# A change to a kernel

A Trainium2 kernel in Tile. Each change is traced through the code before it is run; then its result is given, and at the end why.

## The inputs

From the reference program:

~~~python
D_MODEL = 2048
BATCH = 1
SEQ = 256
DEPTH = 2
N_A_LAYERS = DEPTH // 2
N_B_LAYERS = DEPTH - N_A_LAYERS
CHUNK = 128
A_WIDTH = D_MODEL
A_GROUPS = 8
A_GROUP_DIM = A_WIDTH // A_GROUPS
HEAD_DIM = 64
N_Q_HEADS = D_MODEL // HEAD_DIM
N_KV_HEADS = 4
Q_PER_KV = N_Q_HEADS // N_KV_HEADS
WINDOW = 128
ROPE_THETA = 10000.0
D_FF = 4 * D_MODEL
LN_EPS = 1e-5
DEEPNORM_ALPHA = (2.0 * DEPTH) ** 0.25
DEEPNORM_BETA = (8.0 * DEPTH) ** -0.25
kernel_name = "yoco_sgu_swa_sink_deepnorm_trunk"
_drawn_inputs = setup_inputs
def setup_inputs(seed: int = 0) -> dict:
    key = jax.random.key(seed)
    ks = jax.random.split(key, 20)
    f32 = jnp.float32
    def nrm(k, shape, scale):
        return jax.random.normal(k, shape, f32) * scale
    x = jax.random.normal(ks[0], (BATCH, SEQ, D_MODEL), f32)
    a_w_in = nrm(ks[1], (N_A_LAYERS, D_MODEL, 2 * A_WIDTH), D_MODEL ** -0.5)
    a_b_in = nrm(ks[2], (N_A_LAYERS, 2 * A_WIDTH), 0.02)
    a_ln_v_g = 1.0 + nrm(ks[3], (N_A_LAYERS, A_WIDTH), 0.02)
    a_ln_v_b = nrm(ks[4], (N_A_LAYERS, A_WIDTH), 0.02)
    a_w_s = nrm(ks[5], (N_A_LAYERS, A_GROUPS, CHUNK, CHUNK), CHUNK ** -0.5)
    a_b_s = 1.0 + nrm(ks[6], (N_A_LAYERS, A_GROUPS, CHUNK), 0.1)
    a_w_out = nrm(ks[7], (N_A_LAYERS, A_WIDTH, D_MODEL), DEEPNORM_BETA * A_WIDTH ** -0.5)
    w_k = nrm(ks[8], (D_MODEL, N_KV_HEADS * HEAD_DIM), D_MODEL ** -0.5)
    w_v = nrm(ks[9], (D_MODEL, N_KV_HEADS * HEAD_DIM), DEEPNORM_BETA * D_MODEL ** -0.5)
    kv_w = jnp.concatenate([w_k, w_v], axis=-1)
    kv_b = nrm(ks[10], (2 * N_KV_HEADS * HEAD_DIM,), 0.02)
    b_w_q = nrm(ks[11], (N_B_LAYERS, D_MODEL, N_Q_HEADS * HEAD_DIM), D_MODEL ** -0.5)
    b_b_q = nrm(ks[12], (N_B_LAYERS, N_Q_HEADS * HEAD_DIM), 0.02)
    b_sinks = nrm(ks[13], (N_B_LAYERS, N_Q_HEADS), 1.0)
    b_w_o = nrm(ks[14], (N_B_LAYERS, N_Q_HEADS * HEAD_DIM, D_MODEL),
                DEEPNORM_BETA * (N_Q_HEADS * HEAD_DIM) ** -0.5)
    mlp_w_up = nrm(ks[15], (DEPTH, D_MODEL, D_FF), DEEPNORM_BETA * D_MODEL ** -0.5)
    mlp_w_down = nrm(ks[16], (DEPTH, D_FF, D_MODEL), DEEPNORM_BETA * D_FF ** -0.5)
    ln_g = 1.0 + nrm(ks[17], (DEPTH, 2, D_MODEL), 0.02)
    ln_b = nrm(ks[18], (DEPTH, 2, D_MODEL), 0.02)
    return {"x": x, "a_w_in": a_w_in, "a_b_in": a_b_in, "a_ln_v_g": a_ln_v_g,
            "a_ln_v_b": a_ln_v_b, "a_w_s": a_w_s, "a_b_s": a_b_s, "a_w_out": a_w_out,
            "kv_w": kv_w, "kv_b": kv_b, "b_w_q": b_w_q, "b_b_q": b_b_q,
            "b_sinks": b_sinks, "b_w_o": b_w_o, "mlp_w_up": mlp_w_up,
            "mlp_w_down": mlp_w_down, "ln_g": ln_g, "ln_b": ln_b}
def setup_inputs(seed=0):
    import zlib
    import numpy as np
    out = dict(_drawn_inputs(seed))
    spreads = {}
    factors = {'a_b_in': 8.0,
     'a_ln_v_g': 31.234,
     'a_ln_v_b': 31.882,
     'kv_b': 7.821,
     'b_b_q': 64.0,
     'b_sinks': 8.0,
     'a_b_s': 3.63,
     'b_w_q': 2.919}
    for name, (base, spread) in spreads.items():
        noise = np.random.default_rng([zlib.crc32(name.encode()), seed]).standard_normal(out[name].shape)
        drawn = base * np.exp(spread * noise) if base else spread * noise
        out[name] = __import__('jax').numpy.asarray(drawn.astype(out[name].dtype))
    for name, factor in factors.items():
        out[name] = (out[name] * factor).astype(out[name].dtype)
    return out
~~~

## The kernel

This version passes the check below. Parts that the changes do not touch are left out, as marked.

~~~python
from contextlib import ExitStack
from functools import partial
import numpy as np
import concourse.bass as bass
import concourse.tile as tile
from concourse import mybir
from concourse._compat import with_exitstack
from concourse.masks import make_identity
F32 = mybir.dt.float32
F32R = mybir.dt.float32r
AF = mybir.ActivationFunctionType
ALU = mybir.AluOpType
AX = mybir.AxisListType
P = 128
S = 256
NT = S // P
D = 2048
NK = D // P
DFF = 4 * D
CHUNKS = ((1024, 1),) * 6 + ((2048, 0),)
HD = 64
NQH = D // HD
NKV = 4
QPK = NQH // NKV
NG = 8
ALPHA = 4.0 ** 0.25
EPS = 1e-5
NEG = -3.0e38
TILE = 1024
RAW = 4
SLOTS = 5
EXTRA_SLOTS = 4
STATIONARY = (0, 5, 4, 7, 6, 2, 3)
HELD = (0, 1, 2, 4)
POOL_EVERY = 2
SCORES = (3, 5, 7)
FLIPS = (7, 9, 11)
VALUES = (9, 11, 13)
TAIL_LEAD = 6
TAIL_TURNS = (11, 12, 13, 13)
HEAD_LEAD = 8
HEAD_TURNS = (5, 7, 7, 8)
KV_TURNS = (4, 5, 6, 7)
class Weights:
    def __init__(self, tc, pool, wide, tiles, homes, operands):
        self.tc, self.nc, self.pool, self.wide = tc, tc.nc, pool, wide
        self.tiles, self.homes, self.operands = tiles, homes, operands
        self.others, self.by_pool = [], ()
        self.later = []
        self.borrowed, self.borrowed_from = [], 0
        self.raw, self.parts, self.held = {}, {}, []
        self.n_raw = self.n_split = self.n_used = 0
        self.free = {"w": SLOTS, "extra": 0}
        self.free_raw = {"w": RAW, "wide": 4}
        self.pair = None
        self.extra, self.extra_end = None, 0
        self.in_order = False
    def lend(self, pool, end):
        self.extra, self.extra_end = pool, end
        self.free["extra"] = EXTRA_SLOTS
    def borrow(self, tile, first):
        self.borrowed, self.borrowed_from = [(tile[:, i, 0], tile[:, i, 1]) for i in range(4)], first
    def _place(self, n):
        if n >= self.borrowed_from and self.borrowed:
            return "borrowed", *self.borrowed.pop(0)
        for kind, pool, bufs in (("extra", self.extra, EXTRA_SLOTS), ("w", self.pool, SLOTS)):
            left = self.extra_end - n
            if self.free[kind] and (0 < left <= EXTRA_SLOTS or left > 2 * EXTRA_SLOTS
                                    if kind == "extra" else not 0 < left <= EXTRA_SLOTS):
                self.free[kind] -= 1
                return kind, *(pool.tile([P, TILE], F32R, tag=f"w_{part}", bufs=bufs, name=f"w_{part}")
                               for part in ("hi", "lo"))
        return None
    def ahead(self, n_split=None):
        nc = self.nc
        n_split = len(self.operands) if n_split is None else n_split
        while self.n_split < min(n_split, len(self.operands)):
            place = self._place(self.n_split)
            if place is None:
                break
            kind, hi, lo = place
            at, plus, ended = self.operands[self.n_split]
            self.load(max(at, plus or 0) + 1)
            raw = self.raw[at]
            if plus is not None:
                nc.vector.tensor_tensor(out=raw, in0=raw, in1=self.raw[plus], op=ALU.add)
            for s in self.pieces(self.n_split):
                nc.scalar.copy(out=hi[:, s], in_=raw[:, s])
                engine = nc.gpsimd if self.n_split in self.by_pool else nc.vector
                sub = engine.tensor_tensor(out=lo[:, s], in0=raw[:, s], in1=hi[:, s].bitcast(F32),
                                           op=ALU.subtract)
                if self.in_order:
                    self.tc.keep_in_program_order(sub)
            for n in ended:
                self.raw.pop(n)
                self.free_raw[self.homes[n]] += 1
            self.parts[self.n_split] = (hi, lo, kind)
            self.n_split += 1
    def pieces(self, n):
        return [slice(0, TILE // 2), slice(TILE // 2, TILE)] if n == 0 else [slice(0, TILE)]
    def load(self, n):
        while self.n_raw < min(n, len(self.tiles)):
            home = self.homes[self.n_raw]
            if not self.free_raw[home]:
                break
            if home == "wide" and self.pair is None and self.free_raw[home] < 2:
                break
            self.free_raw[home] -= 1
            if home == "w":
                raw = self.pool.tile([P, TILE], F32, tag="w_raw", bufs=RAW, name="w_raw")
            elif self.pair is None:
                self.pair = self.wide.tile([P, 2, TILE], F32, tag="wide", name="w_wide")
                raw = self.pair[:, 0]
            else:
                raw, self.pair = self.pair[:, 1], None
            for s in self.pieces(self.n_raw):
                self.dma(raw[:, s], self.tiles[self.n_raw][:, s])
            self.raw[self.n_raw] = raw
            self.n_raw += 1
            if self.others:
                self.dma(*self.others.pop(0))
    def dma(self, out, in_):
        self.tc.keep_in_program_order(self.nc.sync.dma_start(out=out, in_=in_))
    def get(self, ahead=None):
        n = self.n_used
        self.n_used += 1
        self.ahead(None if ahead is None else n + 1 + ahead)
        self.load(len(self.tiles))
        for stages in self.later:
            stages.pop(0)()
        self.later[:] = [stages for stages in self.later if stages]
        hi, lo, kind = self.parts.pop(n)
        self.held.append(kind)
        return hi, lo
    def release(self):
        kind = self.held.pop(0)
        if kind != "borrowed":
            self.free[kind] += 1
@with_exitstack
def trunk(ctx: ExitStack, tc: tile.TileContext, t, out):
    nc = tc.nc
    const = ctx.enter_context(tc.tile_pool(name="const", bufs=1))
    wpool = ctx.enter_context(tc.tile_pool(name="wpool", bufs=1))
    big = ctx.enter_context(tc.tile_pool(name="big", bufs=1))
    bc = ctx.enter_context(tc.tile_pool(name="bc", bufs=2))
    work = ctx.enter_context(tc.tile_pool(name="work", bufs=2))
    small = ctx.enter_context(tc.tile_pool(name="small", bufs=2))
    psum = ctx.enter_context(tc.tile_pool(name="psum", bufs=2, space=bass.MemoryType.PSUM))
    tiles, homes, operands = [], [], []
    ends = {}
    def add_tiles(new):
        for w in new:
            tiles.append(w)
            homes.append("w")
            operands.append((len(tiles) - 1, None, (len(tiles) - 1,)))
    def add_strassen(new, home):
        r = len(tiles)
        tiles.extend(new)
        homes.extend([home] * 4)
        operands.extend([(r, None, ()), (r, r + 1, ()), (r + 1, r + 2, (r + 1,)), (r + 2, None, ()),
                         (r, r + 2, (r + 2,)), (r + 3, None, ()), (r, r + 3, (r, r + 3))])
    def tiles_of(name):
        w = t[name]
        return [w[i] for i in range(w.shape[0])]
    for name in ("win_v", "win_u", "wout", "mlp0", "kv", "wq", "wo", "mlp1"):
        if name.startswith("mlp"):
            up, down = tiles_of("up" + name[3:]), tiles_of("down" + name[3:])
            for width, rounds in CHUNKS:
                n_up, n_down = width * D // (P * TILE), width // 256
                add_tiles(up[:n_up])
                del up[:n_up]
                for n in range(rounds):
                    for g in range(width // 512):
                        add_strassen(down[:4], ("w", "wide")[g % 2])
                        del down[:4]
                for n in range(2 * rounds, 4):
                    add_tiles(down[:n_down])
                    del down[:n_down]
        else:
            some = tiles_of(name)
            if name == "wo":
                some = some[0:6] + some[8:14] + some[6:8] + some[14:]
            add_tiles(some)
        ends[name] = len(operands)
    weights = Weights(tc, wpool, bc, tiles, homes, operands)
    weights.by_pool = range(ends["kv"] + 4, ends["wq"], POOL_EVERY)
    ident = const.tile([P, P], F32, name="ident")
    make_identity(nc, ident)
    half = const.tile([P, 1], F32, name="half")
    nc.gpsimd.memset(half, -0.5)
    warm = const.tile([P, 1], F32, name="warm")
    nc.scalar.activation(out=warm, in_=half, func=AF.Gelu)
    zeros = work.tile([P, 512], F32, tag="part", name="zeros")
    nc.vector.memset(zeros, 0.0)
    for n in range(2):
        ps = psum.tile([P, 512], F32, tag="aux", name="ps_w")
        nc.tensor.matmul(out=ps, lhsT=zeros[:, 0:P], rhs=zeros, start=True, stop=True)
    def load_wide(name):
        c = bc.tile([P, D], F32, tag="wide", name=f"b_{name}")
        for s in (slice(0, D // 2), slice(D // 2, D)):
            weights.others.append((c[:, s], t[name][:, s].partition_broadcast(P)))
        return c
    def split(dst_hi, dst_lo, src):
        nc.scalar.copy(out=dst_hi, in_=src)
        nc.vector.tensor_tensor(out=dst_lo, in0=src, in1=dst_hi.bitcast(F32), op=ALU.subtract)
    def by_halves(x):
        return lambda k, part, tok: x[:, k, part * S + tok * P:part * S + (tok + 1) * P]
    def by_pairs(x):
        return lambda k, part, tok: x[:, k // 2, part, k % 2 * NT + tok, :]
    def row_steps(stat, apart=False, nk=NK):
        if apart:
            ps = [psum.tile([P, 512], F32, tag="mm", name="ps_r") for tok in range(NT)]
        else:
            both = psum.tile([P, NT, 512], F32, tag="mm", name="ps_r")
            ps = [both[:, tok, :] for tok in range(NT)]
        def step(i, tok, hi, lo):
            for j in range(2):
                k = 2 * i + j
                wh, wl = hi[:, j * 512:(j + 1) * 512], lo[:, j * 512:(j + 1) * 512]
                xh, xl = (stat(k, part, tok) for part in range(2))
                first, last = k == 0, k == nk - 1
                nc.tensor.matmul(out=ps[tok], lhsT=xh, rhs=wh, start=first, stop=False)
                nc.tensor.matmul(out=ps[tok], lhsT=xh, rhs=wl, start=False, stop=False)
                nc.tensor.matmul(out=ps[tok], lhsT=xl, rhs=wh, start=False, stop=last)
        return ps, [partial(step, i) for i in range(nk // 2)]
    def rows_product(stat, nk=NK):
        ps, steps = row_steps(stat, nk=nk)
        for i, step in enumerate(steps):
            hi, lo = weights.get()
            for tok in range(NT):
                step(tok, hi, lo)
            weights.release()
        return ps
    def col_steps(stat, merged=False):
        ps = psum.tile([P, 2, 2 * S], F32, tag="mm", name="ps_c")
        def step(i, tok, hi, lo):
            for j in range(4):
                k = 4 * i + j
                for b in range(2):
                    w = slice(j * 256 + b * P, j * 256 + (b + 1) * P)
                    first, last = k == 0, k == NK - 1
                    def high():
                        if tok is not None:
                            part, x = (a.rearrange("p (h t) -> p h t", h=2)[:, :, tok * P:(tok + 1) * P]
                                       for a in (ps[:, b, :], stat[:, k, :]))
                            nc.tensor.matmul(out=part, lhsT=hi[:, w], rhs=x,
                                             start=first and tok == 0, stop=last and tok == 1)
                        elif merged:
                            for h in range(2):
                                nc.tensor.matmul(out=ps[:, b, 0:S], lhsT=hi[:, w],
                                                 rhs=stat[:, k, h * S:(h + 1) * S],
                                                 start=first and h == 0, stop=last and h == 1)
                        else:
                            nc.tensor.matmul(out=ps[:, b, :], lhsT=hi[:, w], rhs=stat[:, k, :],
                                             start=first, stop=last)
                    def low():
                        if tok != 0:
                            nc.tensor.matmul(out=ps[:, b, 0:S], lhsT=lo[:, w], rhs=stat[:, k, 0:S],
                                             start=False, stop=False)
                    for half in ((low, high) if last else (high, low)):
                        half()
        return ps, [partial(step, i) for i in range(NK // 4)]
    def cols_product(stat, fillers=None, merged=False):
        ps, steps = col_steps(stat, merged)
        for i, step in enumerate(steps):
            hi, lo = weights.get()
            step(None, hi, lo)
            weights.release()
            if fillers is not None:
                fillers()
        return ps
    turns = []
    def skewed(steps, lead, done=None, turn_at=()):
        held = []
        for i in range(len(steps) + lead):
# ... lines 276 to 289 left out
    def gather_halves(ps, bias=None):
        part = work.tile([P, 2, S], F32, tag="part", name="part")
        if bias is None:
            nc.scalar.copy(out=part, in_=ps[:, :, S:])
        else:
            for b in range(2):
                nc.scalar.activation(out=part[:, b, :], in_=ps[:, b, S:], func=AF.Identity,
                                     bias=bias[:, b:b + 1])
        full = work.tile([P, 2, S], F32, tag="full", name="full")
        nc.vector.tensor_tensor(out=full, in0=ps[:, :, 0:S], in1=part, op=ALU.add)
        return full
    def stats_tile():
        return small.tile([P, NT, 4, 6], F32, tag="stats", name="stats")
    def moments(stats, tok):
        mv = small.tile([P, 2], F32, tag="mv", bufs=4, name="mv")
        nc.vector.bn_aggr(out=mv, in_=stats[:, tok])
        ve = small.tile([P, 1], F32, tag="ve", bufs=4, name="ve")
        nc.vector.tensor_scalar(out=ve, in0=mv[:, 1:2], scalar1=EPS, scalar2=None, op0=ALU.add)
        rstd = small.tile([P, 1], F32, tag="rstd", bufs=4, name="rstd")
        nc.gpsimd.tensor_tensor(out=rstd, in0=ve, in1=half, op=ALU.pow)
        return mv[:, 0:1], rstd
    def norm_rows(acc, stats, g, b, tok, done):
        mu, rstd = moments(stats, tok)
        shift = small.tile([P, 1], F32, tag="shift", bufs=4, name="shift")
# ... lines 314 to 329 left out
    def norm_transposed(acc, stats, g, b, xT, tok):
        def turn(q):
            pt = psum.tile([P, 4, P], F32, tag="aux", name="pt")
            for k in range(4):
                kk = slice((4 * q + k) * P, (4 * q + k + 1) * P)
                nc.tensor.transpose(out=pt[:, k, :], in_=acc[:, tok, kk], identity=ident)
            kk = slice(4 * q, 4 * q + 4)
            split(xT[:, kk, tok * P:(tok + 1) * P], xT[:, kk, S + tok * P:S + (tok + 1) * P], pt)
        norm_rows(acc, stats, g, b, tok, lambda q: turns.append(partial(turn, q)))
    def residual(acc, ps, n, stats, scale, toks=range(NT)):
        s = slice(n * 512, (n + 1) * 512)
        for tok in toks:
            nc.vector.scalar_tensor_tensor(out=acc[:, tok, s], in0=acc[:, tok, s], scalar=scale,
                                           in1=ps[tok], op0=ALU.mult, op1=ALU.add)
            if stats is not None:
                nc.vector.bn_stats(out=stats[:, tok, n, :], in_=acc[:, tok, s])
    def last_rows(x, stat, stats, scale, norm, norm_turns=True):
        ps, steps = row_steps(by_halves(stat), apart=True)
        def done(tok):
            weights.in_order = True
            residual(x, ps, 3, stats, scale, [tok])
            norm(tok)
        skewed(steps, TAIL_LEAD, done, TAIL_TURNS if norm_turns else ())
    def borrow(tag, first):
        if first < len(operands):
            weights.borrow(big.tile([P, 4, 2, TILE], F32R, tag=tag, name="lent"), first)
    def strassen_round(hT, groups, n, held, first, scale):
        own = {3: (0, 1, ALU.subtract), 5: (0, 0, ALU.add), 6: (1, 0, ALU.add)}
        def evict(o, bank):
            if o in own:
                tok, c, op = own[o]
                a = x[:, tok, (n + c) * 512:(n + c + 1) * 512]
                nc.vector.scalar_tensor_tensor(out=a, in0=a, scalar=scale, in1=bank,
                                               op0=ALU.mult, op1=op)
            elif first:
                nc.scalar.copy(out=held[:, HELD.index(o), :], in_=bank)
            else:
                a = held[:, HELD.index(o), :]
                nc.vector.tensor_tensor(out=a, in0=bank, in1=a, op=ALU.add)
        tiles = [psum.tile([P, 2, 512], F32, tag=tag, name="ps_s")
                 for tag in ("mm", "aux", "aux", "mm")]
        banks = [tiles[o // 2][:, o % 2, :] for o in range(7)]
        for g in range(groups):
            for o, a in enumerate(STATIONARY):
                hi, lo = weights.get()
                for j in range(2):
                    k = 2 * g + j
                    wh, wl = hi[:, j * 512:(j + 1) * 512], lo[:, j * 512:(j + 1) * 512]
                    xh, xl = hT[:, k, 0, a, :], hT[:, k, 1, a, :]
                    start, stop = k == 0, k == 2 * groups - 1
                    nc.tensor.matmul(out=banks[o], lhsT=xh, rhs=wh, start=start, stop=False)
                    nc.tensor.matmul(out=banks[o], lhsT=xh, rhs=wl, start=False, stop=False)
                    nc.tensor.matmul(out=banks[o], lhsT=xl, rhs=wh, start=False, stop=stop)
                weights.release()
                if g == groups - 1:
                    evict(o, banks[o])
        if scale != 1.0:
            a = x[:, 1, (n + 1) * 512:(n + 2) * 512]
            nc.scalar.mul(out=a, in_=a, mul=scale)
    def strassen_end(n, held):
        m1, m5, m7, m6 = (held[:, i, :] for i in range(4))
        (x11, x12), (x21, x22) = ([x[:, tok, (n + c) * 512:(n + c + 1) * 512] for c in range(2)]
                                  for tok in range(NT))
        for out, a, b, op in ((m6, m6, m1, ALU.subtract), (x11, x11, m1, ALU.add),
                              (x21, x21, m6, ALU.subtract), (x21, x21, m7, ALU.add),
                              (m5, m6, m5, ALU.subtract), (x12, x12, m5, ALU.add),
                              (x22, x22, m5, ALU.add), (x22, x22, m7, ALU.subtract)):
            yield partial(nc.vector.tensor_tensor, out=out, in0=a, in1=b, op=op)
    def mlp(x, xT, extra, norm, loads, tags, end):
        stats = stats_tile()
        x_tag, h_tag = tags
        helds, ends = {}, []
        for fc, (width, rounds) in enumerate(CHUNKS):
            last = fc == len(CHUNKS) - 1
            def act(c, ps):
                part = work.tile([P, 2, S], F32, tag="part", name="part")
                nc.scalar.copy(out=part, in_=ps[:, :, S:])
                full = work.tile([P, 2, S], F32, tag="full", name="full")
                def square():
                    nc.vector.tensor_tensor(out=full, in0=ps[:, :, 0:S], in1=part, op=ALU.add)
                    if rounds:
                        nc.scalar.activation(out=full, in_=full, func=AF.Relu)
                        nc.scalar.activation(out=full, in_=full, func=AF.Square)
                    else:
                        nc.vector.scalar_tensor_tensor(out=full, in0=full, scalar=0.0, in1=full,
                                                       op0=ALU.max, op1=ALU.mult)
                def keep():
                    if not rounds:
                        split(hT[:, 2 * c:2 * c + 2, 0:S], hT[:, 2 * c:2 * c + 2, S:], full)
                        return
                    a = full.rearrange("p b (t q) -> p (b t) q", t=NT)
                    b = work.tile([P, 4, P], F32, tag="part", name="sums")
                    nc.vector.tensor_tensor(out=b[:, 0:2], in0=a[:, 0:4:3],
                                            in1=a[:, 1:2].to_broadcast([P, 2, P]), op=ALU.subtract)
                    nc.vector.tensor_tensor(out=b[:, 2], in0=a[:, 0], in1=b[:, 1], op=ALU.add)
                    nc.vector.tensor_tensor(out=b[:, 3], in0=b[:, 2], in1=a[:, 2], op=ALU.subtract)
                    split(hT[:, c, 0, 0:4], hT[:, c, 1, 0:4], a)
                    split(hT[:, c, 0, 4:8], hT[:, c, 1, 4:8], b)
                weights.later.append([square, keep])
            c0 = 0
            if last:
                loads()
            if fc == 0:
                c0 = HEAD_LEAD // 4
                heads = [col_steps(xT) for _ in range(c0)]
                skewed([f for _, steps in heads for f in steps], HEAD_LEAD, turn_at=HEAD_TURNS)
            shape = [P, width // 256, 2, 8, P] if rounds else [P, NK, 2 * S]
            hT = big.tile(shape, F32R, tag=h_tag, name="hT")
            stat = by_pairs(hT) if rounds else by_halves(hT)
            scale = ALPHA if fc == 0 else 1.0
            with tc.manual_schedule(engines={mybir.EngineType.DVE, mybir.EngineType.Activation}):
                if fc == 0:
                    for c in range(c0):
                        act(c, heads[c][0])
                for c in range(c0, width // 256):
                    act(c, cols_product(xT))
                    if ends:
                        ends.pop(0)()
                    if c == 2:
                        weights.in_order = False
                if last:
                    borrow(x_tag, end)
                for n in range(0, 2 * rounds, 2):
                    first = n not in helds
                    if first:
                        helds[n] = extra.tile([P, 4, 512], F32, tag=f"held{n}", name="held")
                    strassen_round(hT, width // 512, n, helds[n], first, scale)
                for n in [n for n in helds if not any(n < 2 * r for _, r in CHUNKS[fc + 1:])]:
                    ends += strassen_end(n, helds.pop(n))
                for n in range(2 * rounds, 3 if last else 4):
                    residual(x, rows_product(stat, width // P), n, stats if last else None, scale)
            if last:
                last_rows(x, hT, stats, scale, partial(norm, stats, hT), end < len(operands))
    cos = const.tile([P, S], F32, name="cos")
    sin = const.tile([P, S], F32, name="sin")
    bk = const.tile([P, 2], F32, name="bk")
    bq = const.tile([P, NK], F32, name="bq")
    bvv = const.tile([P, NKV * HD], F32, name="bvv")
    sink = const.tile([P, NQH], F32, name="sink")
    mask = const.tile([P, 2 * P], F32, name="mask")
# ... lines 470 to 474 left out
    x = big.tile([P, NT, D], F32, tag="xa", name="x")
    xT = big.tile([P, NK, 2 * S], F32R, tag="A", name="xT")
    with tc.tile_pool(name="gating", bufs=1) as gp:
        raw = gp.tile([P, NK, S], F32, tag="uT", name="raw")
# ... lines 479 to 486 left out
        bv = gp.tile([P, NK, S], F32, tag="uT", name="bv").rearrange("p k s -> p (k s)")
# ... lines 488 to 490 left out
        bs = gp.tile([P, NG * P], F32, name="bs")
        wsT = gp.tile([P, NG, P], F32, name="wsT")
        lnv_g = bc.tile([P, D], F32, tag="wide", name="lnv_g")
        lnv_b = bc.tile([P, D], F32, tag="wide", name="lnv_b")
        bu = gp.tile([P, NK], F32, name="bu")
# ... lines 496 to 507 left out
        v = gp.tile([P, NT, D], F32, name="v")
        vstats = stats_tile()
        for n in range(4):
# ... lines 511 to 515 left out
            for tok in range(NT):
                tmp = work.tile([P, 512], F32, tag="part", name="tmp")
# ... lines 518 to 520 left out
        def norm_v():
            for tok in range(NT):
                mu, rstd = moments(vstats, tok)
                for q in range(4):
                    s = slice(q * 512, (q + 1) * 512)
                    nc.vector.scalar_tensor_tensor(out=v[:, tok, s], in0=v[:, tok, s], scalar=mu,
                                                   in1=lnv_g[:, s], op0=ALU.subtract, op1=ALU.mult)
                    nc.vector.scalar_tensor_tensor(out=v[:, tok, s], in0=v[:, tok, s], scalar=rstd,
                                                   in1=lnv_b[:, s], op0=ALU.mult, op1=ALU.add)
        uT = gp.tile([P, NK, S], F32, tag="uT", name="uT")
        yT = big.tile([P, NK, 2 * S], F32R, tag="B", name="yT")
        def gate(g):
            ps = psum.tile([P, 2, NT, P], F32, tag="aux", name="ps_g")
# ... lines 534 to 538 left out
            sg = work.tile([P, 2 * NT, P], F32, tag="part", name="sg")
# ... lines 540 to 542 left out
            y = work.tile([P, 2, S], F32, tag="full", name="y")
# ... lines 544 to 559 left out
    stats = stats_tile()
    g0, b0 = load_wide("ln_g00"), load_wide("ln_b00")
    with tc.tile_pool(name="extra0", bufs=1) as extra:
# ... lines 563 to 567 left out
        kept = []
        def norm(stats, hT, tok):
            kept[2:] = [hT]
            norm_transposed(x, stats, *kept, tok)
# ... lines 572 to 574 left out
    with tc.tile_pool(name="attn", bufs=2) as attn:
        def rope(full, scale):
            swap = attn.tile([P, 2, S], F32, tag="swap", name="swap")
# ... lines 578 to 592 left out
        psk, steps = col_steps(xT)
        psv = psum.tile([P, NT, 512], F32, tag="mm", name="ps_v")
        def v_step(i, tok, hi, lo):
            for j in range(4):
                k = 4 * i + j
                wh, wl = hi[:, j * 256:(j + 1) * 256], lo[:, j * 256:(j + 1) * 256]
                o = psv[:, tok, 0:256]
                xh = xT[:, k, tok * P:(tok + 1) * P]
                xl = xT[:, k, S + tok * P:S + (tok + 1) * P]
                first, last = k == 0, k == NK - 1
                nc.tensor.matmul(out=o, lhsT=xh, rhs=wh, start=first, stop=False)
                nc.tensor.matmul(out=o, lhsT=xh, rhs=wl, start=False, stop=False)
                nc.tensor.matmul(out=o, lhsT=xl, rhs=wh, start=False, stop=last)
        skewed(steps + [partial(v_step, i) for i in range(NK // 4)], HEAD_LEAD, turn_at=KV_TURNS)
        weights.in_order = False
        kr = rope(gather_halves(psk, bk), 1.0)
        kT = attn.tile([P, 2, NKV, S], F32R, bufs=1, name="kT")
# ... lines 610 to 617 left out
        vv = work.tile([P, NT, NKV, HD], F32, tag="full", name="vv")
        nc.vector.tensor_tensor(out=vv.rearrange("p n g d -> p n (g d)"), in0=psv[:, :, 0:256],
                                in1=bvv.unsqueeze(1).to_broadcast([P, NT, NKV * HD]), op=ALU.add)
        vp = attn.tile([P, NT, NKV, 2 * HD], F32R, bufs=1, name="vp")
        split(vp[:, :, :, 0:HD], vp[:, :, :, HD:], vv)
        oT = big.tile([P, NK, 2 * S], F32R, tag="B", name="oT")
        def attention(g, qT):
            units = [(0, 0, 8, 1), (1, 0, 4, 2), (1, 4, 4, 2)]
            st = {}
            def scores(u):
                n, h0, nh, nb = units[u]
                sc = psum.tile([P, 1024], F32, tag="aux", name="sc")
# ... lines 630 to 636 left out
                p = attn.tile([P, nh, w], F32, tag="p", bufs=3, name="p")
# ... lines 638 to 641 left out
                top = small.tile([P, nh], F32, tag="top", bufs=3, name="top")
# ... lines 643 to 645 left out
                es = small.tile([P, nh], F32, tag="es", bufs=3, name="es")
# ... lines 647 to 649 left out
                den = small.tile([P, nh], F32, tag="den", bufs=3, name="den")
# ... lines 651 to 654 left out
                rinv = small.tile([P, nh], F32, tag="rinv", bufs=3, name="rinv")
# ... lines 656 to 660 left out
            def flip(u):
                n, h0, nh, nb = units[u]
                p = st["p", u]
                ps = psum.tile([P, 8, P], F32, tag="aux", name="ps_p")
                for i in range(nh):
                    for b in range(nb):
                        nc.tensor.transpose(out=ps[:, i * nb + b, :], in_=p[:, i, b * P:(b + 1) * P],
                                            identity=ident)
                pT = bc.tile([P, 2, 8, P], F32R, tag="wide", name="pT")
                split(pT[:, 0], pT[:, 1], ps)
                st["pT", u] = pT
            def values(u):
# ... lines 673 to 675 left out
                ps = psum.tile([P, 2, 512], F32, tag="aux", name="ps_o")
# ... lines 677 to 682 left out
                part = work.tile([P, 512], F32, tag="part", name="part_o")
                o = work.tile([P, 512], F32, tag="full", name="o")
# ... lines 685 to 695 left out
        steps = []
        slot = 0
        def do_steps():
            nonlocal slot
            slot += 1
            for at, step in sorted((s for s in steps if s[0] <= slot), key=lambda s: s[0]):
                step()
            steps[:] = [s for s in steps if s[0] > slot]
        for g in range(NKV):
            qT = attn.tile([P, QPK, S], F32R, tag="qT", bufs=1, name="qT")
            for c in range(2):
                ps = cols_product(xT, do_steps, merged=True)
                q = work.tile([P, 2, S], F32, tag="full", name="q")
# ... lines 709 to 721 left out
        stats = stats_tile()
        both = [row_steps(by_halves(oT)) for _ in range(2)]
        for n, tiles in ((0, range(6)), (1, range(6)), (0, range(6, 8)), (1, range(6, 8))):
# ... lines 725 to 733 left out
    extra = ctx.enter_context(tc.tile_pool(name="extra1", bufs=1))
# ... lines 735 to 738 left out
    wide = []
    def norm_out(stats, hT, tok):
        def store(q):
            s = slice(q * 512, (q + 1) * 512)
            nc.sync.dma_start(out=out[tok * P:(tok + 1) * P, s], in_=x[:, tok, s])
        norm_rows(x, stats, *wide, tok, store)
    mlp(x, oT, extra, norm_out, lambda: wide.extend((load_wide("ln_g11"), load_wide("ln_b11"))),
        ("B", "A"), ends["mlp1"])
def row_tiles(w):
    k, n = w.shape
    return w.reshape(k // 256, 2, P, n // 512, 512).transpose(3, 0, 2, 1, 4).reshape(-1, P, TILE)
def col_tiles(w):
    k, n = w.shape
    return w.reshape(k // 512, 4, P, n // 256, 256).transpose(3, 0, 2, 1, 4).reshape(-1, P, TILE)
def strassen_tiles(w):
    b = w.reshape(-1, 2, 2, P, 2, 512).transpose(0, 2, 4, 3, 1, 5).reshape(-1, 4, P, TILE)
    return b[:, [0, 1, 3, 2]].reshape(-1, P, TILE)
def down_tiles(w):
    parts, at = [], 0
    for width, rounds in CHUNKS:
        rows = w[at:at + width]
        at += width
        parts += [strassen_tiles(rows[:, n * 1024:(n + 1) * 1024]) for n in range(rounds)]
        if rounds < 2:
            parts.append(row_tiles(rows[:, rounds * 1024:]))
    return np.concatenate(parts)
def by_partition(v):
    return v.reshape(-1, P).T
def tables():
    f32 = np.float32
    freq = f32(10000.0) ** (-np.arange(0, HD, 2, dtype=f32) / f32(HD))
    ang = np.arange(S, dtype=f32)[:, None] * freq[None, :]
    cos, sin = np.cos(ang).T, np.sin(ang).T
    return np.concatenate([cos] * 4).astype(f32), np.concatenate([-sin, sin] * 2).astype(f32)
def layout(i):
    a = {k: np.asarray(v) for k, v in i.items()}
# ... lines 775 to 797 left out
def kernel(**inputs):
    import concourse.bacc as bacc
    from concourse.bass_utils import run_bass_kernel_spmd
    arrays = layout(inputs)
    nc = bacc.Bacc("TRN2", target_bir_lowering=False, num_devices=1)
    t = {k: nc.dram_tensor(f"in_{k}", v.shape, mybir.dt.from_np(v.dtype), kind="ExternalInput").ap()
         for k, v in arrays.items()}
    out = nc.dram_tensor("out", (S, D), F32, kind="ExternalOutput").ap()
    with tile.TileContext(nc) as tc:
        trunk(tc, t, out)
    r = run_bass_kernel_spmd(nc, [{f"in_{k}": v for k, v in arrays.items()}], core_ids=[0])
    return r.results[0]["out"].reshape(1, S, D)
~~~

## The check

Each version is built for the chip and then run in the instruction-level simulator with its race detector on. The run must end, and the outputs must be finite and agree with the reference within bounds. A version can fail by a data race, a semaphore race, a deadlock, NaN or inf, wrong values, a read of memory that it has not written, or a refusal by the build. The simulator fills memory that was never written with NaN and refuses most reads of bytes that still belong to an earlier tile. Tile gives a tile its slot at its first write; tiles of one tag take their slots in the order in which the code first writes them, while other ready work may be reordered; a deadlock over slots is found when the kernel is built.

## Change 1, to the kernel above

~~~diff
--- before.py
+++ after.py
@@ -30,8 +30,8 @@
 RAW = 4
 SLOTS = 5
 EXTRA_SLOTS = 4
-STATIONARY = (0, 5, 4, 7, 6, 2, 3)
-HELD = (0, 1, 2, 4)
+STATIONARY = (0, 7, 5, 4, 6, 2, 3)
+HELD = (0, 2, 3, 4)
 POOL_EVERY = 2
 SCORES = (3, 5, 7)
 FLIPS = (7, 9, 11)
@@ -41,6 +41,20 @@
 HEAD_LEAD = 8
 HEAD_TURNS = (5, 7, 7, 8)
 KV_TURNS = (4, 5, 6, 7)
+def down_steps(groups, rounds):
+    plain = [("plain", (n, i)) for n in range(2 * rounds, 4) for i in range(2 * groups)]
+    if not rounds:
+        return plain
+    steps = []
+    for part in (range(4), range(4, 7)):
+        steps += [("strassen", (g, o)) for g in range(groups) for o in part]
+    every = -(-len(steps) // len(plain))
+    out = []
+    for i, step in enumerate(steps):
+        out.append(step)
+        if (i + 1) % every == 0 and plain:
+            out.append(plain.pop(0))
+    return out + plain
 class Weights:
     def __init__(self, tc, pool, wide, tiles, homes, operands):
         self.tc, self.nc, self.pool, self.wide = tc, tc.nc, pool, wide
@@ -51,8 +65,8 @@
         self.raw, self.parts, self.held = {}, {}, []
         self.n_raw = self.n_split = self.n_used = 0
         self.free = {"w": SLOTS, "extra": 0}
-        self.free_raw = {"w": RAW, "wide": 4}
-        self.pair = None
+        self.free_raw = RAW
+        self.pairs = []
         self.extra, self.extra_end = None, 0
         self.in_order = False
     def lend(self, pool, end):
@@ -79,40 +93,50 @@
             if place is None:
                 break
             kind, hi, lo = place
-            at, plus, ended = self.operands[self.n_split]
-            self.load(max(at, plus or 0) + 1)
+            at, add, ended = self.operands[self.n_split]
+            self.load(max((at,) + (add or ())) + 1)
             raw = self.raw[at]
-            if plus is not None:
-                nc.vector.tensor_tensor(out=raw, in0=raw, in1=self.raw[plus], op=ALU.add)
             for s in self.pieces(self.n_split):
                 nc.scalar.copy(out=hi[:, s], in_=raw[:, s])
+                if add is not None:
+                    into, plus = (self.raw[n] for n in add)
+                    nc.vector.tensor_tensor(out=into, in0=into, in1=plus, op=ALU.add)
                 engine = nc.gpsimd if self.n_split in self.by_pool else nc.vector
                 sub = engine.tensor_tensor(out=lo[:, s], in0=raw[:, s], in1=hi[:, s].bitcast(F32),
                                            op=ALU.subtract)
                 if self.in_order:
                     self.tc.keep_in_program_order(sub)
             for n in ended:
-                self.raw.pop(n)
-                self.free_raw[self.homes[n]] += 1
+                self.end(n)
             self.parts[self.n_split] = (hi, lo, kind)
             self.n_split += 1
+    def end(self, n):
+        self.raw.pop(n)
+        if self.homes[n] == "w":
+            self.free_raw += 1
+            return
+        for pair in self.pairs:
+            if n in pair[1]:
+                pair[2].append(n)
+        self.pairs = [pair for pair in self.pairs if len(pair[2]) < 2]
     def pieces(self, n):
         return [slice(0, TILE // 2), slice(TILE // 2, TILE)] if n == 0 else [slice(0, TILE)]
     def load(self, n):
         while self.n_raw < min(n, len(self.tiles)):
-            home = self.homes[self.n_raw]
-            if not self.free_raw[home]:
-                break
-            if home == "wide" and self.pair is None and self.free_raw[home] < 2:
-                break
-            self.free_raw[home] -= 1
-            if home == "w":
+            if self.homes[self.n_raw] == "w":
+                if not self.free_raw:
+                    break
+                self.free_raw -= 1
                 raw = self.pool.tile([P, TILE], F32, tag="w_raw", bufs=RAW, name="w_raw")
-            elif self.pair is None:
-                self.pair = self.wide.tile([P, 2, TILE], F32, tag="wide", name="w_wide")
-                raw = self.pair[:, 0]
             else:
-                raw, self.pair = self.pair[:, 1], None
+                if not self.pairs or len(self.pairs[-1][1]) == 2:
+                    if len(self.pairs) == 2:
+                        break
+                    self.pairs.append((self.wide.tile([P, 2, TILE], F32, tag="wide", name="w_wide"),
+                                       [], []))
+                pair, began, _ = self.pairs[-1]
+                raw = pair[:, len(began)]
+                began.append(self.n_raw)
             for s in self.pieces(self.n_raw):
                 self.dma(raw[:, s], self.tiles[self.n_raw][:, s])
             self.raw[self.n_raw] = raw
@@ -153,12 +177,26 @@
             tiles.append(w)
             homes.append("w")
             operands.append((len(tiles) - 1, None, (len(tiles) - 1,)))
-    def add_strassen(new, home):
-        r = len(tiles)
-        tiles.extend(new)
-        homes.extend([home] * 4)
-        operands.extend([(r, None, ()), (r, r + 1, ()), (r + 1, r + 2, (r + 1,)), (r + 2, None, ()),
-                         (r, r + 2, (r + 2,)), (r + 3, None, ()), (r, r + 3, (r, r + 3))])
+    def add_down(width, rounds, down):
+        groups = width // 512
+        at = {}
+        for kind, i in down_steps(groups, rounds):
+            if kind == "plain":
+                add_tiles([down.pop(0)])
+                continue
+            g, o = i
+            for name in {0: ("B11",), 1: ("B22", "B12"), 5: ("B21",)}.get(o, ()):
+                at[g, name] = len(tiles)
+                tiles.append(down.pop(0))
+                homes.append("wide" if name in ("B11", "B12") else "w")
+            b11, b12, b22, b21 = (at.get((g, name)) for name in ("B11", "B12", "B22", "B21"))
+            operands.append([(b11, None, ()),
+                             (b22, (b11, b12), ()),
+                             (b11, (b12, b22), ()),
+                             (b12, (b11, b22), (b12, b22)),
+                             (b11, None, ()),
+                             (b21, (b11, b21), (b21,)),
+                             (b11, None, (b11,))][o])
     def tiles_of(name):
         w = t[name]
         return [w[i] for i in range(w.shape[0])]
@@ -166,16 +204,10 @@
         if name.startswith("mlp"):
             up, down = tiles_of("up" + name[3:]), tiles_of("down" + name[3:])
             for width, rounds in CHUNKS:
-                n_up, n_down = width * D // (P * TILE), width // 256
+                n_up = width * D // (P * TILE)
                 add_tiles(up[:n_up])
                 del up[:n_up]
-                for n in range(rounds):
-                    for g in range(width // 512):
-                        add_strassen(down[:4], ("w", "wide")[g % 2])
-                        del down[:4]
-                for n in range(2 * rounds, 4):
-                    add_tiles(down[:n_down])
-                    del down[:n_down]
+                add_down(width, rounds, down)
         else:
             some = tiles_of(name)
             if name == "wo":
@@ -200,9 +232,13 @@
         for s in (slice(0, D // 2), slice(D // 2, D)):
             weights.others.append((c[:, s], t[name][:, s].partition_broadcast(P)))
         return c
+    def high(dst_hi, src):
+        nc.scalar.copy(out=dst_hi, in_=src)
+    def low(dst_lo, src, dst_hi):
+        nc.vector.tensor_tensor(out=dst_lo, in0=src, in1=dst_hi.bitcast(F32), op=ALU.subtract)
     def split(dst_hi, dst_lo, src):
-        nc.scalar.copy(out=dst_hi, in_=src)
-        nc.vector.tensor_tensor(out=dst_lo, in0=src, in1=dst_hi.bitcast(F32), op=ALU.subtract)
+        high(dst_hi, src)
+        low(dst_lo, src, dst_hi)
     def by_halves(x):
         return lambda k, part, tok: x[:, k, part * S + tok * P:part * S + (tok + 1) * P]
     def by_pairs(x):
@@ -353,8 +389,9 @@
     def borrow(tag, first):
         if first < len(operands):
             weights.borrow(big.tile([P, 4, 2, TILE], F32R, tag=tag, name="lent"), first)
-    def strassen_round(hT, groups, n, held, first, scale):
-        own = {3: (0, 1, ALU.subtract), 5: (0, 0, ALU.add), 6: (1, 0, ALU.add)}
+    def strassen_steps(hT, groups, n, held, first, scale):
+        own = {1: (0, 1, ALU.subtract), 5: (0, 0, ALU.add), 6: (1, 0, ALU.add)}
+        banks = {}
         def evict(o, bank):
             if o in own:
                 tok, c, op = own[o]
@@ -366,26 +403,26 @@
             else:
                 a = held[:, HELD.index(o), :]
                 nc.vector.tensor_tensor(out=a, in0=bank, in1=a, op=ALU.add)
-        tiles = [psum.tile([P, 2, 512], F32, tag=tag, name="ps_s")
-                 for tag in ("mm", "aux", "aux", "mm")]
-        banks = [tiles[o // 2][:, o % 2, :] for o in range(7)]
-        for g in range(groups):
-            for o, a in enumerate(STATIONARY):
-                hi, lo = weights.get()
-                for j in range(2):
-                    k = 2 * g + j
-                    wh, wl = hi[:, j * 512:(j + 1) * 512], lo[:, j * 512:(j + 1) * 512]
-                    xh, xl = hT[:, k, 0, a, :], hT[:, k, 1, a, :]
-                    start, stop = k == 0, k == 2 * groups - 1
-                    nc.tensor.matmul(out=banks[o], lhsT=xh, rhs=wh, start=start, stop=False)
-                    nc.tensor.matmul(out=banks[o], lhsT=xh, rhs=wl, start=False, stop=False)
-                    nc.tensor.matmul(out=banks[o], lhsT=xl, rhs=wh, start=False, stop=stop)
-                weights.release()
-                if g == groups - 1:
-                    evict(o, banks[o])
-        if scale != 1.0:
-            a = x[:, 1, (n + 1) * 512:(n + 2) * 512]
-            nc.scalar.mul(out=a, in_=a, mul=scale)
+            if o == 6 and scale != 1.0:
+                a = x[:, 1, (n + 1) * 512:(n + 2) * 512]
+                nc.scalar.mul(out=a, in_=a, mul=scale)
+        def step(g, o):
+            if o not in banks:
+                two = psum.tile([P, 2, 512], F32, tag="aux", name="ps_s")
+                banks[o], banks[o + 1] = two[:, 0, :], two[:, 1, :]
+            hi, lo = weights.get()
+            for j in range(2):
+                k = 2 * g + j
+                wh, wl = hi[:, j * 512:(j + 1) * 512], lo[:, j * 512:(j + 1) * 512]
+                xh, xl = (hT[:, k, part, STATIONARY[o], :] for part in range(2))
+                start, stop = k == 0, k == 2 * groups - 1
+                nc.tensor.matmul(out=banks[o], lhsT=xh, rhs=wh, start=start, stop=False)
+                nc.tensor.matmul(out=banks[o], lhsT=xh, rhs=wl, start=False, stop=False)
+                nc.tensor.matmul(out=banks[o], lhsT=xl, rhs=wh, start=False, stop=stop)
+            weights.release()
+            if g == groups - 1:
+                evict(o, banks[o])
+        return step
     def strassen_end(n, held):
         m1, m5, m7, m6 = (held[:, i, :] for i in range(4))
         (x11, x12), (x21, x22) = ([x[:, tok, (n + c) * 512:(n + c + 1) * 512] for c in range(2)]
@@ -398,34 +435,41 @@
     def mlp(x, xT, extra, norm, loads, tags, end):
         stats = stats_tile()
         x_tag, h_tag = tags
-        helds, ends = {}, []
+        held, ends = None, []
         for fc, (width, rounds) in enumerate(CHUNKS):
             last = fc == len(CHUNKS) - 1
             def act(c, ps):
                 part = work.tile([P, 2, S], F32, tag="part", name="part")
                 nc.scalar.copy(out=part, in_=ps[:, :, S:])
                 full = work.tile([P, 2, S], F32, tag="full", name="full")
-                def square():
+                def gather():
                     nc.vector.tensor_tensor(out=full, in0=ps[:, :, 0:S], in1=part, op=ALU.add)
-                    if rounds:
-                        nc.scalar.activation(out=full, in_=full, func=AF.Relu)
-                        nc.scalar.activation(out=full, in_=full, func=AF.Square)
-                    else:
+                    if not rounds:
                         nc.vector.scalar_tensor_tensor(out=full, in0=full, scalar=0.0, in1=full,
                                                        op0=ALU.max, op1=ALU.mult)
-                def keep():
-                    if not rounds:
-                        split(hT[:, 2 * c:2 * c + 2, 0:S], hT[:, 2 * c:2 * c + 2, S:], full)
-                        return
-                    a = full.rearrange("p b (t q) -> p (b t) q", t=NT)
+                if not rounds:
+                    hi, lo = (hT[:, 2 * c:2 * c + 2, i * S:(i + 1) * S] for i in range(2))
+                    weights.later.append([gather, partial(high, hi, full), partial(low, lo, full, hi)])
+                    return
+                a = full.rearrange("p b (t q) -> p (b t) q", t=NT)
+                his, los = ([hT[:, c, i, h:h + 4] for h in (0, 4)] for i in range(2))
+                sums = []
+                def square():
+                    nc.scalar.activation(out=full, in_=full, func=AF.Relu)
+                    nc.scalar.activation(out=full, in_=full, func=AF.Square)
+                def add():
                     b = work.tile([P, 4, P], F32, tag="part", name="sums")
                     nc.vector.tensor_tensor(out=b[:, 0:2], in0=a[:, 0:4:3],
                                             in1=a[:, 1:2].to_broadcast([P, 2, P]), op=ALU.subtract)
                     nc.vector.tensor_tensor(out=b[:, 2], in0=a[:, 0], in1=b[:, 1], op=ALU.add)
                     nc.vector.tensor_tensor(out=b[:, 3], in0=b[:, 2], in1=a[:, 2], op=ALU.subtract)
-                    split(hT[:, c, 0, 0:4], hT[:, c, 1, 0:4], a)
-                    split(hT[:, c, 0, 4:8], hT[:, c, 1, 4:8], b)
-                weights.later.append([square, keep])
+                    high(his[0], a)
+                    sums.append(b)
+                def both():
+                    high(his[1], sums[0])
+                    low(los[0], a, his[0])
+                    low(los[1], sums[0], his[1])
+                weights.later.append([gather, square, add, both])
             c0 = 0
             if last:
                 loads()
@@ -449,15 +493,29 @@
                         weights.in_order = False
                 if last:
                     borrow(x_tag, end)
-                for n in range(0, 2 * rounds, 2):
-                    first = n not in helds
+                strassen, rows = None, {}
+                if rounds:
+                    first = held is None
                     if first:
-                        helds[n] = extra.tile([P, 4, 512], F32, tag=f"held{n}", name="held")
-                    strassen_round(hT, width // 512, n, helds[n], first, scale)
-                for n in [n for n in helds if not any(n < 2 * r for _, r in CHUNKS[fc + 1:])]:
-                    ends += strassen_end(n, helds.pop(n))
-                for n in range(2 * rounds, 3 if last else 4):
-                    residual(x, rows_product(stat, width // P), n, stats if last else None, scale)
+                        held = extra.tile([P, 4, 512], F32, name="held")
+                    strassen = strassen_steps(hT, width // 512, 0, held, first, scale)
+                for kind, i in down_steps(width // 512, rounds):
+                    if kind == "strassen":
+                        strassen(*i)
+                        continue
+                    n, i = i
+                    if n == 3 and last:
+                        break
+                    if n not in rows:
+                        rows[n] = row_steps(stat, nk=width // P)
+                    hi, lo = weights.get()
+                    for tok in range(NT):
+                        rows[n][1][i](tok, hi, lo)
+                    weights.release()
+                    if i == width // 256 - 1:
+                        residual(x, rows[n][0], n, stats if last else None, scale)
+                if rounds and not any(r for _, r in CHUNKS[fc + 1:]):
+                    ends += strassen_end(0, held)
             if last:
                 last_rows(x, hT, stats, scale, partial(norm, stats, hT), end < len(operands))
     cos = const.tile([P, S], F32, name="cos")
@@ -750,18 +808,20 @@
 def col_tiles(w):
     k, n = w.shape
     return w.reshape(k // 512, 4, P, n // 256, 256).transpose(3, 0, 2, 1, 4).reshape(-1, P, TILE)
-def strassen_tiles(w):
-    b = w.reshape(-1, 2, 2, P, 2, 512).transpose(0, 2, 4, 3, 1, 5).reshape(-1, 4, P, TILE)
-    return b[:, [0, 1, 3, 2]].reshape(-1, P, TILE)
 def down_tiles(w):
-    parts, at = [], 0
+    out, at = [], 0
     for width, rounds in CHUNKS:
-        rows = w[at:at + width]
+        c = w[at:at + width].reshape(-1, P, 4, 512)
         at += width
-        parts += [strassen_tiles(rows[:, n * 1024:(n + 1) * 1024]) for n in range(rounds)]
-        if rounds < 2:
-            parts.append(row_tiles(rows[:, rounds * 1024:]))
-    return np.concatenate(parts)
+        for kind, i in down_steps(width // 512, rounds):
+            if kind == "plain":
+                n, k = i
+                out.append(c[2 * k:2 * k + 2, :, n])
+                continue
+            g, o = i
+            for r, n in {0: ((0, 0),), 1: ((1, 1), (0, 1)), 5: ((1, 0),)}.get(o, ()):
+                out.append(c[4 * g + r:4 * g + 4:2, :, n])
+    return np.stack(out).transpose(0, 2, 1, 3).reshape(-1, P, TILE)
 def by_partition(v):
     return v.reshape(-1, P).T
 def tables():
~~~

### Trace

**Step 1. The hunks.**
- `STATIONARY`, `HELD`: which stationary block goes with product o, and which products are held.
- `down_steps`: one order of strassen and plain steps.
- `Weights`: a counter for `w_raw`, a list `pairs` for tag `wide`, and `add` run between the hi copy and the lo subtraction.
- `add_down`: new order of tiles, homes and operands.
- `high`, `low`: `split` in two parts.
- `strassen_steps`: pairs of PSUM banks taken from `aux` only; evictions per step; the scaling inside `evict`.
- `act`: up to four deferred stages.
- `mlp`: the interleaved loop, one `held`.
- `down_tiles`: host layout.

**Step 2. The order.** For width 1024, groups = 2, plain has 2·4 = 8 entries, strassen 14, `every` = 2. The result is S00 S01 P20 S02 S03 P21 S10 S11 P22 S12 S13 P23 S04 S05 P30 S06 S14 P31 S15 S16 P32 P33 (Sgo, Pni). That is 22 operands, as before, so `ends` and `extra_end` keep their values. For width 2048, rounds = 0, the list is n = 0..3 with i = 0..7, n outermost: 32 operands.

**Step 3. Host layout.** Does each tile hold what its operand expects? `c` has 128-row blocks. For o=1, `((1, 1), (0, 1))` gives B22 then B12, matching `("B22", "B12")`. `c[4*g+r:4*g+4:2]` takes blocks 4g+r and 4g+r+2, which are half r of k = 2g and 2g+1. Stack and transpose give [N, P, 2, 512], so j comes before the column, as `hi[:, j * 512:...]` reads it. Plain takes blocks 2i, 2i+1, and `by_pairs` reads `k // 2`, `k % 2 * NT + tok`. These agree. `layout` is left out, but the printed caller of the removed `strassen_tiles` was `down_tiles` alone.

**Step 4. The in-place sums.** Could an add spoil the raw between hi and lo? In o=1, hi is B22, then B11 += B12, then lo reads B22: untouched. In o=2, `at` is B11 (now B11+B12) and B12 += B22. In o=3, `at` is B12+B22, and B11 gains B22, becoming T = B11+B12+B22; B12 and B22 end. o=4 is T. o=5 is B21, and B11 becomes T+B21. o=6 is T+B21. No `into` equals its own `at`. Only operand 0 has two pieces, and it has no add.

**Step 5. The algebra.** The stationary slots are 0 = A11, 1 = A21, 2 = A12, 3 = A22, 4 = A11−A21, 5 = A22−A21, 6 = A11+A22−A21, 7 = slot 6 − A12. The products are o0 = A11·B11, o1 = s7·B22, o2 = s5(B11+B12), o3 = s4(B12+B22), o4 = s6·T, o5 = A12·B21, o6 = A22(T+B21).
`HELD` (0, 2, 3, 4) gives m1, m5, m7, m6 = o0, o2, o3, o4.
x12 = −o1 + (o4−o0) − o2 = A12·B22 + A11·B12. Right.
x21 = o6 − (o4−o0) + o3 = A22·B21 + A21·B11. Right.
x11 = o5+o0. Right.
x22 = o4−o0−o2−o3 = s6·T − A11·B11 − s5(B11+B12) − s4(B12+B22). With s6 = A11+s5 this is A11(B12+B22) + s5·B22 − s4(B12+B22) = A21·B12 + A22·B22. Right.

**Step 6. Scaling.** For fc = 0, x12, x11 and x21 are scaled by their own evictions at o=1, 5, 6, and x22 by `nc.scalar.mul` at o=6. `evict` runs only at g = 1, so each happens once. `strassen_end(0, held)` is formed at fc = 5 only; its eight operations are popped over the eight products of fc = 6, before the residuals on n = 0, 1.

**Step 7. PSUM.** `mm` and `aux` have two slots of two banks each, eight banks. S00 takes aux for o=0,1 and S02 takes it for 2,3. S04 needs the first slot: S10 and S11 evicted it earlier in the trace. S06 needs the second: S12 and S13 evicted it. The next chunk's S00 needs the 4,5 slot, evicted at S15. `banks[7]` is never read. On mm, P20 takes the slot of product c=2, P30 that of c=3, both gathered by then, and each is evicted by a residual. Each open accumulation group has its own bank, so no start flag clears another group's bits (the Trainium skill's PSUM page puts the zero region at one bank by the written quadrants). Evictions read a bank whose group has stopped, and Tile orders accesses by bank.

**Step 8. Deferred stages.** Is hT read before its write is emitted? One stage runs per `get`. Product c+1 has four gets, so gather, square, add and both finish for c. For c=3 the gets are S00, S01, P20, S02; `both` is emitted before the matmuls of S02. Up to there the reads are k = 0, 1. The first read of block 3 is S10 (k = 2, 3). It is written by then. In the last chunk c=7 has three stages, done at i=2, and its k = 14, 15 are read at i=7. The two heads of fc=0 run side by side: part0, part1, then sums0, sums1 in the slots freed by gather0 and gather1. `act(2)` asks for a part after both `both` stages. The slices `his`, `los` come from the current hT.

**Step 9. Raw tiles.** Can `load` stop short and leave `self.raw[at]` missing? Wide tiles come as B11(0), B12(0), B11(1), B12(1), so each pair is one g. At S10 one pair lives and a second is allowed. S06 and S16 end them; any following chunk's S00 is split after both. The w raws live at a needed load are at most one B22 besides those being consumed, against RAW = 4. No missing key is reached.

**Step 10. Slots of tag `wide`.** B11 of fc=0 now comes at tile 16, where the old code first used wide at 20. Could its DMA wait for norm scales whose readers stand behind it? Lookahead is nine split slots, four borrowed ones and four raws, less the six slots that the skewed tail still holds at its last `get`, so tile 16 is loaded no earlier than a few gets into the up tiles, after `norm(tok)` of the preceding projection was traced. `norm_rows` and `skewed` are partly left out, but the printed callback defers only transposes and the `split` of their result. Later pairs are requested after `end`, so the readers they wait for are already in the trace and nothing loops in program order on DVE or Activation. At fc=6 `loads()` takes the two slots after all strassen operands were split. Attention's last `pT` is traced after the eleventh of the 32 tiles of wo, still out of reach of mlp1's first pair.

**Step 11. Legality, space, names.** The new adds are fp32 SBUF tensors on VectorE; `high` and `low` are the two operations of `split`, with unchanged shapes. One `held` replaces the `held0` of the same size. The `high`, `low` inside `col_steps` are local. `break` at n == 3 leaves exactly the last eight operands to `last_rows`.

**Step 12. Weighing.** No fault was found. The riskiest new access is the in-place add into B11 across the two phases while other operands are cut from it; it is closed by the order of the list in `add_down` together with `hi` and `lo` reading `raw[at]`, never `into`. The second is the earlier wide load, closed by the lookahead count and `len(self.pairs) == 2`. The remaining doubt is the left-out lines. The forecast is a pass.

Verdict before the run: it passes the check (chance of passing: 88 in 100).

### Result

The version passed the check. It also gave the right result on a Trainium2 chip.

## Why change 1 passed

A near version deadlocked:

~~~text
DeadlockException: Deadlock detected!
Tile part_2771 (needed by I-2772, InstTensorCopy from kernel.py::443) is waiting for a slot of tag 'part' (without tag= or offset=, a tile's tag is its name) of pool 'work' (bufs=2); all of that tag's slots are held by sums_2720, sums_2725.
Tile w_raw_2805 (needed by I-2806, InstDMACopy from kernel.py::147) is waiting for a slot of tag 'w_raw' (without tag= or offset=, a tile's tag is its name) of pool 'wpool' (bufs=4); all of that tag's slots are held by w_raw_2664, w_raw_2668, w_raw_2718, w_raw_2780.
[cut]
~~~

From that version to this one:

~~~diff
--- before.py
+++ after.py
@@ -469,6 +469,6 @@
                     high(his[1], sums[0])
                     low(los[0], a, his[0])
-                weights.later.append([gather, square, add, both,
-                                      lambda: low(los[1], sums[0], his[1])])
+                    low(los[1], sums[0], his[1])
+                weights.later.append([gather, square, add, both])
             c0 = 0
             if last:
~~~

The tightest place is the first chunk. Two heads are queued together, so `later` holds two stage lists, and both fill tag `part` (two slots) with a `sums` tile. Product c=2 has four `get` calls, each popping one stage per list: `gather`, `square`, `add`, `both`. The last reader of each `sums`, `low(los[1], sums[0], his[1])`, sits in `both`, so it is traced at the fourth `get`, before `act(2, ...)` writes a new `part`.

The near version made that read a fifth stage, due at the first `get` of product c=3, after the `part` copy. Its message matches: `part_2771` waits for slots held by `sums_2720` and `sums_2725`. The likely cycle: Activation order is fixed by `manual_schedule`, so the hi copies in the next `ahead` queue behind the blocked copy. VectorE's lo subtractions need those copies, and they precede the fifth-stage `low`. The full `w_raw` tag fits splits that cannot finish.

The rule comes from the code and the message: a rotating slot's last reader must be traced before the write that reuses the slot, when both engines keep program order and that reader stands behind work that waits for what is queued behind that write. A clean chip run is reported for the passing version. The near version gave no program.

The trace in hindsight. Step 8 decided it: it counted one stage per `get`, four `get` calls per product, and put `act(2)` after both `both` stages. Recounting gives 22 operands per narrow chunk, 32 in the last, first wide tile at 16 against 20, eight PSUM banks, and the same algebra. Step 12 named the in-place B11 sums as riskiest, although the near version broke on the `part` slots of step 8. Step 10 rested partly on the left-out `norm_rows` and `skewed`, and step 3 left `layout` open; the passing run settles both doubts for this version.

To carry over. When deferred stages are popped one per operand fetch, count the stages against the fetches before the next write of the same rotating tag, including the case where two stage lists are pending together. The last reader must be traced before the write that reuses its slot, when the engines keep program order and that reader stands behind work that waits for what is queued behind that write.
